# A change to a kernel

A Trainium2 kernel in Tile. Each change is traced through the code before it is run; then its result is given, and at the end why.

## The inputs

From the reference program:

~~~python
D_MODEL = 1024
BATCH = 1
SEQ = 1024
DEPTH = 1
MEM_LEN = 256
EPS = 1e-6
CHUNK = 64
SSD_D_INNER = D_MODEL
SSD_HEAD_DIM = 64
SSD_HEADS = SSD_D_INNER // SSD_HEAD_DIM
SSD_GROUPS = 2
SSD_STATE = 128
SSD_CONV = 4
SSD_CONV_CH = SSD_D_INNER + 2 * SSD_GROUPS * SSD_STATE
DT_MIN = 1e-3
DT_MAX = 1e-1
GLA_HEADS = 4
GLA_DK = D_MODEL // 2
GLA_DV = D_MODEL
GLA_HEAD_K = GLA_DK // GLA_HEADS
GLA_HEAD_V = GLA_DV // GLA_HEADS
GLA_GATE_RANK = 16
GLA_TAU = 16.0
XATTN_HEADS = 4
XATTN_HEAD_DIM = D_MODEL // XATTN_HEADS
D_FF = -((-8 * D_MODEL) // (3 * 256)) * 256
IN_SIZES = (SSD_D_INNER, SSD_CONV_CH, SSD_HEADS,
            GLA_DK, GLA_DK, GLA_DV, GLA_DV, GLA_GATE_RANK,
            D_MODEL, D_MODEL)
IN_WIDTH = sum(IN_SIZES)
kernel_name = "hybrid_ssd_gla_gated_merge_block"
~~~

The reference program's inputs, by name, type and shape:

~~~text
x: float32 [1, 1024, 1024]
mem: float32 [1, 256, 1024]
norm_mix: float32 [1, 1024]
w_in: float32 [1, 1024, 7712]
ssd_conv_w: float32 [1, 4, 1, 1536]
ssd_conv_b: float32 [1, 1536]
ssd_dt_bias: float32 [1, 16]
ssd_A_log: float32 [1, 16]
ssd_D: float32 [1, 16]
ssd_norm: float32 [1, 1024]
gla_w_a2: float32 [1, 16, 512]
gla_b_a: float32 [1, 512]
gla_norm: float32 [1, 256]
w_up_ssd: float32 [1, 1024, 1024]
w_up_gla: float32 [1, 1024, 1024]
w_o: float32 [1, 1024, 1024]
norm_xattn: float32 [1, 1024]
norm_mem: float32 [1, 1024]
w_xq: float32 [1, 1024, 1024]
w_xkv: float32 [1, 1024, 2048]
w_xo: float32 [1, 1024, 1024]
norm_ffn: float32 [1, 1024]
w_ffn_in: float32 [1, 1024, 5632]
w_ffn_out: float32 [1, 2816, 1024]
norm_final: float32 [1024]
~~~

## The kernel

This version passes the check below. Parts that the changes do not touch are left out, as marked.

~~~python
import math
from contextlib import ExitStack
import concourse.bass as bass
import concourse.tile as tile
from concourse import mybir
from concourse._compat import with_exitstack
from concourse.masks import make_identity
F32 = mybir.dt.float32
F32R = mybir.dt.float32r
I32 = mybir.dt.int32
AF = mybir.ActivationFunctionType
ALU = mybir.AluOpType
AX = mybir.AxisListType
P = 128
TOK = 1024
D = 1024
NB = D // P
HALF = TOK // 2
# ... lines 19 to 23 left out
CH = 128
# ... lines 25 to 30 left out
PRIO = 1000
# ... lines 32 to 55 left out
def block_kernel(ctx: ExitStack, tc: tile.TileContext, t: dict, out: bass.AP):
# ... lines 57 to 59 left out
    DVE, POOL = Meter(nc.vector, now, 0.06, 1.04e-3), Meter(nc.gpsimd, now, 0.08, 2.25e-3)
    def either(ap, slack=0.0):
        return POOL if POOL.after(ap) - slack < DVE.after(ap) else DVE
    def pool(name, bufs=1, space=None, stack=None):
        kw = {"reuse_waits": "tile"} if space is None else {"space": space}
        return (stack or ctx).enter_context(tc.tile_pool(name=name, bufs=bufs, **kw))
    cp = pool("const")
# ... lines 67 to 87 left out
    wos_d = dram("wos_d", 2 * D, HALF)
    ugs_d = dram("ugs_d", 2 * D, HALF)
    xqs_d = dram("xqs_d", 2 * D, HALF)
# ... lines 91 to 97 left out
    add = lambda e, o, a, b: e.tensor_tensor(o, a, b, ALU.add)
    sub = lambda e, o, a, b: e.tensor_tensor(o, a, b, ALU.subtract)
    mul = lambda e, o, a, b: e.tensor_tensor(o, a, b, ALU.mult)
    ahead = lambda: tc.high_priority(offset=AHEAD)
    pinned = tc.keep_in_program_order
    ALL = slice(0, HALF)
    half = lambda j: slice(j * HALF, (j + 1) * HALF)
# ... lines 105 to 113 left out
    sums = {"aux": pool("sa0", 2, stack=auxst)}
# ... lines 115 to 122 left out
    xt = [slot("op", name="xt") for _ in range(4)]
# ... lines 124 to 128 left out
    ident = cp.tile([P, P], F32, name="ident")
    make_identity(nc, ident)
    triu = cp.tile([P, P], F32, name="triu")
    ones = cp.tile([P, P], F32, name="ones")
    POOL.memset(ones, 1.0)
    POOL.affine_select(out=triu, in_=ones, pattern=[[1, P]], compare_op=ALU.is_ge, fill=0.0, base=0,
                       channel_multiplier=-1)
    mhalf = cp.tile([P, 8], F32, name="mhalf")
    POOL.memset(mhalf, -0.5)
    gcol, at = {}, 0
    cols = cp.tile([P, 2, 112], F32, name="cols")
# ... lines 140 to 157 left out
    dcol = cp.tile([P, NB], F32, name="dcol")
    dtb = cp.tile([P, NH], F32, name="dtb")
    alog = cp.tile([P, NH], F32, name="alog")
    dd = cp.tile([P, NH], F32, name="dd")
# ... lines 162 to 164 left out
    def rsqrt(o, v, scale):
        DVE.tensor_scalar(o, v, scale, EPS, ALU.mult, ALU.add)
        POOL.tensor_tensor(o, o, mhalf[:, :o.shape[1]], ALU.pow)
# ... lines 168 to 170 left out
    def split(src, hi, lo, e=None, neg=False, pin=lambda x: x):
        if neg:
            pin(ACT.activation(hi, src, AF.Copy, scale=-1.0))
            pin(DVE.scalar_tensor_tensor(lo, src, -1.0, hi, ALU.mult, ALU.subtract))
        else:
            pin(ACT.activation(hi, src, AF.Copy))
            pin(sub(e or DVE, lo, src, hi))
    def wring():
        return [wp.tile([P, 640], F32R, name=n, tag=n, bufs=3)[:, :528] for n in ("whi", "wlo")]
    class Operands:
        PLAN = {"B11": (((0, 0),), (0, 0), None),
                "B21": (((1, 0),), (1, 0), None),
                "T1": (((0, 1),), (0, 0), (sub, (0, 1), (0, 0))),
                "B22": (((1, 1),), (1, 1), None),
                "T2": ((), (0, 0), (sub, (1, 1), (0, 0))),
                "T3": ((), (0, 1), (sub, (1, 1), (0, 1))),
                "T4": ((), (1, 0), (sub, (1, 0), (0, 0)))}
        def __init__(s, hb, kh, first=None, key="op", swap=0, last_key=None, order=None):
            s.B, s.kh, s.key, s.done, s.swap = {}, kh, key, 0, swap
            s.order = order or tuple(s.PLAN)
            s.last_key = last_key or key
            s.steps = s.build(hb, kh, first or (lambda *a: None))
        def upto(s, n):
            while s.done < min(n, 7 * s.kh):
                next(s.steps)
                s.done += 1
        def __getitem__(s, name):
            s.upto((s.order.index(name) + 1) * s.kh)
            return s.B[name]
        def build(s, hb, kh, first):
            blk = hb if callable(hb) else lambda: hb
            for name in s.order:
                new, of, comb = s.PLAN[name]
                o = s.B[name] = [slot(s.last_key if name == "T4" else s.key, (P, kh, HALF), F32R, name=name + x) for x in "hl"]
                for k in range(kh):
                    q = lambda ij: blk()[ij[0] * kh + k][:, half(ij[1] ^ s.swap)]
# ... lines 207 to 212 left out
    class Unit:
# ... lines 214 to 217 left out
        def load(s):
            if s.raw is None:
# ... lines 220 to 223 left out
        def left(s, name):
            A11, A12, A21, A22 = s.a(0, 0), s.a(0, 1), s.a(1, 0), s.a(1, 1)
            e = s.e or either(A11, 2.0)
            if name in ("T1", "T2") and s.S1 is None:
                s.S1 = sums[s.side].tile([P, s.kh, P], F32, name="sa", tag="sa", bufs=2)
                add(e, s.S1, A21, A22)
            if name in ("T2", "B22") and s.S2 is None:
                s.S2 = sums[s.side].tile([P, s.kh, P], F32, name="sa", tag="sa", bufs=2)
                sub(e, s.S2, s.S1, A11)
            if name == "B22":
                sub(s.e or either(A11, 2.0), A12, A12, s.S2)
            elif name == "T3":
                sub(e, A21, A11, A21)
# ... lines 237 to 239 left out
        def q(s, i, j):
            return s.o[:, i, half(j)]
# ... lines 242 to 244 left out
        def step(s, name, B, cs=ALL, again=False):
            s.load()
            kh = s.kh
            if name == "B11":
                s.banks, s.swap, s.u = {}, B.swap, False
# ... lines 250 to 258 left out
            xh, xl = B[name]
# ... lines 260 to 271 left out
        def evac(s, name, p, cs):
            q = lambda i, j: s.q(i, j ^ s.swap)[:, cs]
            with ahead():
# ... lines 275 to 278 left out
                elif name == "T1":
                    add(DVE, q(1, 1), p, q(1, 0))
                elif name in ("B22", "T2"):
                    add(DVE, q(0, 1), p, q(0, 1) if s.u else q(1, 0))
                elif name == "T3":
                    add(DVE, q(1, 1), p, q(1, 1))
                else:
                    add(DVE, q(1, 0), p[:, cs], q(1, 0))
            s.done(name, cs)
        def done(s, name, cs=ALL):
# ... lines 289 to 292 left out
            if ij and cs == ALL:
                s.fin(ij[0], ij[1] ^ s.swap)
    class PartUnit(Unit):
# ... lines 296 to 298 left out
        def evac(s, name, p, cs):
# ... lines 300 to 302 left out
            if name == "B21":
                get(0, 0)
                with ahead():
                    add(DVE, q(0, 0), p, b(0, 0))
                return s.done(name)
            super().evac(name, p, cs)
            for ij in {"T1": ((1, 1),), "B22": ((0, 1), (1, 0))}.get(name, ()):
                get(*ij)
                add(either(p), q(*ij), q(*ij), b(*ij))
    lag = [1]
    posts = {}
    def settle(*key):
        k = key if key else next(iter(posts), None)
# ... lines 316 to 324 left out
    def group(units, B, then=(), nxt=None, frm=6, products=7, order=None):
# ... lines 326 to 329 left out
        for n, name in enumerate((order or (CHAIN if many > 1 else SPACED))[:products]):
            for x, u in enumerate(units):
                u.step(name, B)
                if many > 1:
                    B.upto((n + 1) * B.kh - (-(x + 1) * B.kh // many))
# ... lines 335 to 345 left out
    def run(main, *rest, prio=0):
        owed = [0.0] * len(rest)
        for _ in main:
            for i, (g, rate) in enumerate(rest):
                owed[i] += rate
                while owed[i] >= 1.0:
                    owed[i] -= 1.0
                    with tc.high_priority(offset=prio):
                        next(g, None)
    def waiting(g, n):
        for _ in range(n):
            yield
        for _ in g:
            yield
    def chain(gs):
        for g in gs:
            yield from g
    def drain(g):
        for _ in g:
            pass
    def singles(units, B, then=()):
        for u, nxt in zip(units, list(units[1:]) + [None]):
            yield from group([u], B, [nxt] if nxt else then)
    def store_rows(dst, func=None):
        def mk(base):
            def post(i, j, ap):
                if func is not None:
                    ACT.activation(ap, ap, func)
                SP.dma_start(dst[base + i * P:base + (i + 1) * P, half(j)], ap)
            return post
        return mk
    def weight_sums(todo):
        jobs = []
        for A, d, n, k0 in todo:
            put = lambda m, d=d, n=n, k0=k0, kn=A.shape[2]: (
                d[(m * n + k0) * P:(m * n + k0 + kn) * P].rearrange("(k p) c -> p k c", p=P))
            q = {(i, j): A[j][:, :, half(i)] for i in range(2) for j in range(2)}
            jobs.append([(put(0), q[1, 0], 0), (put(2), q[0, 0], 0), (put(0), q[1, 1], 1), (put(2), q[1, 0], 1),
                         (put(1), put(0), 0), (put(3), q[0, 1], 0), (put(1), q[0, 0], 1), (put(3), put(1), 1)])
        for step in zip(*jobs):
            for o, a, more in step:
                kn = o.shape[1]
                for c in (slice(0, kn // 2), slice(kn // 2, kn)) if more and kn > 3 else (slice(0, kn),):
                    if more:
                        pinned(POOL.dma_start(o[:, c], a[:, c], accum_op=ALU.add))
                    else:
                        pinned(POOL.dma_start(o, a))
                    yield
    def w_in_units(c0, n, mk):
        return [Unit(t["w_in"], 0, c0 + 256 * u, post=mk(256 * u)) for u in range(n)]
    class Stats:
        def __init__(s, pl, tag="sq", bufs=1):
# ... lines 398 to 404 stand in the diff
                ACT.activation(dst, ap, AF.Square)
            else:
                q = s.pl.tile([P, HALF], F32, name="sq", tag=s.tag, bufs=s.bufs)[:, cs]
                ACT.activation(q, ap, AF.Square)
# ... lines 409 to 415 stand in the diff
            for n, c in enumerate(cs):
                PE.matmul(p[:, c:c + 1], s.sum[:, (4 * j + c) * P:(4 * j + c + 1) * P], ones[:, :1], start=True,
                          stop=s.rest is None)
                if s.rest is not None:
                    PE.matmul(p[:, c:c + 1], s.rest[:, n * P:(n + 1) * P], ones[:, :1], start=False, stop=True)
            s.rest = None
            with ahead():
                rsqrt(s.r[:, 4 * j + cs[0]:4 * j + cs[-1] + 1], p[:, cs[0]:cs[-1] + 1], 1.0 / D)
        def rows(s, j, pin=lambda x: x):
            p = bank()
            spread(p, s.r[:, 4 * j:4 * j + 4], 4, pin)
            ACT.activation(s.sum[:, half(j)], p, AF.Copy)
    kv_raw, kv_bank = {}, [acc]
    def load_kv_w(c0, parts=(0,), between=None):
        x = kv_raw[c0] = slot("op", (P, NB, 256), name="raw")
        n = NB // len(parts)
        for k in parts:
            SP.dma_start(x[:, k:k + n], t["w_xkv"][k * P:(k + n) * P, c0:c0 + 256].rearrange("(k p) c -> p k c", p=P))
            if between and k == 0:
                between()
    kv_cols = list(range(D, 2 * D, 256)) + list(range(0, D, 256))
    load_kv_w(kv_cols[0], range(0, NB, 4), lambda: load_x(0))
    load_x(1)
    load_kv_w(kv_cols[1])
    load_x(2)
    load_x(3)
    load_kv_w(kv_cols[2])
    load_kv_w(kv_cols[3])
    hs = [slot("aux", name="hs") for _ in range(4)]
    blocks = lambda ss: [b[:, i] for b in ss for i in range(2)]
    hb = blocks(hs)
    xr = cp.tile([P, NCH], F32, name="xr")
    mss = cp.tile([P, 2], F32, name="mss")
# ... lines 449 to 453 left out
    for k in range(NB):
# ... lines 455 to 457 left out
        ACT.activation(mh[:, k], p[:, :MEM], AF.Copy, scale=col("norm_mem", k))
        DVE.scalar_tensor_tensor(ml[:, k], p[:, :MEM], col("norm_mem", k), mh[:, k], ALU.mult, ALU.subtract)
# ... lines 460 to 467 left out
    def kv_unit(c0):
# ... lines 469 to 492 left out
        for i in range(2):
            if c0 < D:
                mul(DVE, s[:, i], pa[i][:, :256], mbc)
            else:
                ACT.activation(s[:, i], pa[i][:, :256], AF.Copy, scale=mss[:, i:i + 1])
# ... lines 498 to 501 left out
    def x_steps():
        for j in range(2):
            for c in range(4 * j, 4 * j + 4):
                v = wide(xt[c // 2][:, c % 2])
                if c % 2:
                    DVE.scalar_tensor_tensor(hs[2][:, :, HALF:], v, 1.0, v, ALU.mult, ALU.mult, accum_out=xr[:, c:c + 1])
# ... lines 508 to 513 left out
            ACT.activation(rbc[:, half(j)], p, AF.Copy)
            yield
            for k in range(NB):
# ... lines 517 to 523 left out
                DVE.scalar_tensor_tensor(hb[k][:, half(j)], xs[:, k % 4], col("norm_mix", k), rbc[:, half(j)], ALU.mult,
                                         ALU.mult)
                if k % 4 == 3:
                    SP.dma_start(xT_d[(k - 3) * P:(k + 1) * P, half(j)].rearrange("(k p) s -> p k s", p=P), xs)
                yield
    B = Operands(hb, 4)
# ... lines 530 to 542 left out
    def v_steps():
        for pr in range(2):
# ... lines 545 to 549 left out
            def vfin(i, j, ap):
                SP.dma_start(v_d[half(j), 512 * pr + 256 * i:512 * pr + 256 * i + 256]
                             .rearrange("(a p) c -> p a c", p=P), ap[:, :, :256])
                POOL.tensor_copy(small[:, 4 * j:4 * j + 4, 8 * i:8 * i + 8], ap[:, :, 256:])
            sa = vp.tile([P, 4, HW], F32, name="vsa", tag="vsa")
            for n, name in enumerate(CHAIN):
                parts = []
                with ahead():
                    if name == "T1":
                        add(DVE, sa, A21, A22)
                    elif name == "B22":
                        sub(DVE, sa, sa, A11)
                        sub(DVE, A12, A12, sa)
                    elif name == "T2":
                        sub(DVE, A21, A11, A21)
# ... lines 565 to 570 left out
                xh, xl = B[name]
                if n == 5 and pr == 0:
                    load_v(1, (0,))
                if n in (0, 2, 4):
                    pa = [acc()[:, :HW] for _ in range(4)]
                for a4 in range(4):
# ... lines 577 to 585 left out
                    with ahead():
# ... lines 587 to 590 left out
                        else:
                            ij = ((1, 1), (0, 1), (0, 1), (1, 1), (1, 0))[n - 2]
                            add(DVE, g(*ij), p, g(*ij) if n > 3 else g(1, 0))
                    B.upto((n + 1) * B.kh + a4 + 1)
# ... lines 595 to 598 left out
    kvg = chain(kv_unit(c) for c in kv_cols)
    xg = x_steps()
    load_v(0)
    next(xg)
    for n in range(12):
        next(kvg)
        if n == 3:
            mem_scale()
        for _ in range(2):
            next(xg, None)
        if n > 3:
            B.upto(n - 3)
    drain(xg)
# ... lines 612 to 617 left out
    run(vg, (kvg, 1.2))
# ... lines 619 to 630 left out
    def conv(u, unit):
# ... lines 632 to 635 left out
        for i in range(2):
# ... lines 637 to 639 left out
            ACT.activation(c, row, AF.Identity, scale=tap(3), bias=col("conv_b", b))
            for m in range(3):
                s_ = 3 - m
                DVE.scalar_tensor_tensor(c[:, s_:], row[:, :TOK - s_], tap(m), c[:, s_:], ALU.mult, ALU.add)
# ... lines 644 to 649 left out
    def ssd_prep():
# ... lines 651 to 653 left out
        add(DVE, xb, dt_t, bc(dtb))
# ... lines 655 to 657 left out
        ACT.activation(e, e, AF.Exp, scale=-1.0)
        ACT.activation(l, e, AF.Ln, bias=1.0)
        DVE.tensor_scalar(q, e, -0.25, 1.0 / 3.0, ALU.mult, ALU.add)
        mul(DVE, q, q, e)
        DVE.tensor_scalar(q, q, -1.0, 0.5, ALU.mult, ALU.add)
        mul(DVE, q, q, e)
        DVE.tensor_scalar(q, q, -1.0, 1.0, ALU.mult, ALU.add)
# ... lines 665 to 667 left out
        DVE.scalar_tensor_tensor(dtv, xb, 0.0, l, ALU.max, ALU.add)
        a = gp.tile([P, NCH, NH], F32, name="adt", tag="adt")
        DVE.scalar_tensor_tensor(a, dtv, -1.0, bc(ea), ALU.mult, ALU.mult)
        for i in range(2):
            POOL.tensor_copy(dcol[i * 64:(i + 1) * 64], dd[i * 64:(i + 1) * 64].rearrange("p (j a) -> p a j", a=2)[:, i])
# ... lines 673 to 682 left out
        sub(DVE, dec, p3[:, :P], cs)
# ... lines 684 to 686 left out
    def gla_prep():
# ... lines 688 to 691 left out
        sub(DVE, wa2[32:48], w3[32:48], wa2[32:48])
# ... lines 693 to 695 left out
        sub(DVE, a3[:, :, 16:32], a1_t, a3[:, :, 0:16])
# ... lines 697 to 700 left out
        POOL.memset(keep, 1.0)
        for c in range(NCH):
            POOL.memset(keep[:, c * CH:c * CH + 1], 0.0)
# ... lines 704 to 710 left out
        for h in range(4):
            x, y = xs[h], ys[h]
            for j in range(2):
                p = bank()
                PE.matmul(p, wa2[:, h * P:(h + 1) * P], a1T[:, half(j)], start=True, stop=True)
                ACT.activation(x[:, half(j)], p, AF.Identity, bias=col("b_a", h))
            ACT.activation(y, x, AF.Abs)
            yield
            ACT.activation(y, y, AF.Exp, scale=-1.0)
            yield
        for h in range(4):
            x, y = xs[h], ys[h]
            if h == 0:
                lb = gp.tile([P, 1], F32, name="lb", tag="lb")
                ACT.activation(lb, ys[3][:, TOK - 1:], AF.Copy, scale=0.0, bias=1.0)
            ACT.activation(y, y, AF.Ln, bias=lb)
            yield
            pinned(DVE.scalar_tensor_tensor(x, x, 0.0, y, ALU.min, ALU.subtract))
            yield
            pinned(DVE.tensor_tensor_scan(y, keep, x, 0.0, ALU.mult, ALU.add))
# ... lines 731 to 733 left out
            pinned(sub(DVE, xv, yv, bm.to_broadcast([P, NCH, CH])))
            SP.dma_start(bd_d[h * P:(h + 1) * P, :], x)
            POOL.tensor_copy(ebm[:, h], bm.rearrange("p c o -> p (c o)"))
            POOL.tensor_copy(ebl[:, h], bl.rearrange("p c o -> p (c o)"))
            POOL.tensor_copy(ewl[:, h], xv[:, :, CH - 1:CH].rearrange("p c o -> p (c o)"))
            yield
        for e in (ebm, ebl, ewl):
            ACT.activation(e, e, AF.Exp, scale=1.0 / TAU)
# ... lines 742 to 745 left out
    ru = w_in_units(R0, 4, store_rows(sr_d))
    qk = w_in_units(Q0, 2, store_rows(q_d)) + w_in_units(K0, 2, store_rows(k_d))
    gs = w_in_units(GS0, 4, store_rows(gs_d))
    gg = w_in_units(GG0, 4, store_rows(gg_d))
    prep = chain([ssd_prep(), gla_prep()])
    run(singles(zu, B, xu[:1]), (prep, 1.0))
    drain(prep)
# ... lines 753 to 758 left out
    for g in range(2):
        POOL.memset(state[g], 0.0)
    dt_h = dtv.rearrange("p c h -> p (c h)")
    class SSD:
# ... lines 763 to 790 left out
        def decay(s):
            s.e = sp_.tile([P, GH, CH], F32, name="e", tag="e", bufs=2)
            for h in range(GH):
                ACT.activation(s.e[:, h], s.csb[:, h], AF.Relu, bias=cs[:, s.i0 + h:s.i0 + h + 1], scale=-1.0)
            ACT.activation(s.e, s.e, AF.Exp, scale=-1.0)
            ACT.activation(s.csb, s.csb, AF.Exp)
            s.xc = sp_.tile([P, GH, 64], F32, name="xc", tag="xc", bufs=1)
            mul(POOL, s.xc, s.xd, s.heads(dec, 64))
# ... lines 799 to 802 left out
        def scan(s):
# ... lines 804 to 815 left out
            mul(POOL, st, st, s.heads(ec, 64))
            s.pst = p
        def update(s):
            st = state[s.g]
            pinned(add(DVE, st, s.pst.rearrange("p (h d) -> p h d", d=64), st))
        def gate(s):
            s.y = sp_.tile([P, 4, CH], F32, name="y", tag="y", bufs=3)
            for k in range(4):
                DVE.scalar_tensor_tensor(s.y[:, k], s.L[:, k], dcol[:, s.g * 4 + k:s.g * 4 + k + 1],
                                         s.py[:, k * P:(k + 1) * P], ALU.mult, ALU.add)
            mul(POOL, s.y, s.y, s.L[:, 4:8])
        def square(s):
            s.sq = sp_.tile([P, 4, CH], F32, name="sq", tag="sq", bufs=1)
            pinned(ACT.activation(s.sq, s.y, AF.Square))
        def sum(s):
            sq = s.sq
            s.rd = sp_.tile([P, CH], F32, name="rd", tag="rd", bufs=2)
            pinned(add(DVE, sq[:, 0:2], sq[:, 0:2], sq[:, 2:4]))
            add(DVE, s.rd, sq[:, 0], sq[:, 1])
# ... lines 835 to 844 left out
    def ssd_steps():
# ... lines 846 to 848 left out
        for _ in range(1):
# ... lines 850 to 853 left out
        for _ in range(7):
            yield
        for i in range(n + 2):
# ... lines 857 to 872 left out
                z.stat()
            if b:
                b.decay()
            if c:
                c.load_cs()
            if a:
                a.update()
            for _ in range(3 if i == 0 else 1):
                yield
            if a:
                a.square()
                yield
    it = [SSD(c, g) for c in range(NCH) for g in range(2)]
    cvp = pool("conv", 1, stack=st2)
    pend = iter(())
    for n, u in enumerate(XU):
        run(group([xu[n]], B, (xu + ru)[n + 1:n + 2]), (pend, 1.0))
        drain(pend)
        pend = conv(u, xu[n])
        if n == 2:
            it[0].csb = sl_.tile([P, GH, CH], F32, name="xz", tag="xz", bufs=3)
            it[0].fetch_cs()
        if n == 4:
            it[0].load()
    drain(pend)
    st2.close()
    sp_ = pool("ssd", 1, stack=st3)
# ... lines 900 to 908 stand in the diff
    gl = pool("gla", 1, stack=st4)
    S = gl.tile([P, 4, 256], F32, name="S", tag="S")
    POOL.memset(S, 0.0)
    attm = [gl.tile([P, 4, CH], F32, name=f"attm{i}", tag=f"attm{i}") for i in range(2)]
    for i in range(2):
        POOL.memset(attm[i], 0.0)
    tri_i = triu.bitcast(I32)
    class GLA:
        def __init__(s, c):
            s.c, s.tk = c, slice(c * CH, (c + 1) * CH)
        def load_qk(s):
            s.qk = gl.tile([P, 8, CH], F32, name="qk", tag="qk", bufs=3)
            for i, d in enumerate((q_d, k_d)):
                SP.dma_start(s.qk[:, 4 * i:4 * i + 4], d[:, s.tk].rearrange("(k p) s -> p k s", p=P))
        def load(s):
            tk = s.tk
            s.bd = gl.tile([P, 4, CH], F32, name="bd", tag="bd", bufs=2)
            SP.dma_start(s.bd, bd_d[:, tk].rearrange("(k p) s -> p k s", p=P))
            s.v = gl.tile([P, D], F32, name="v", tag="v", bufs=2)
            SP.dma_start(s.v, v_d[tk, :])
        def decay(s):
            e = gl.tile([P, 4, CH], F32, name="e", tag="e", bufs=1)
            ACT.activation(e, s.bd, AF.Exp, scale=1.0 / TAU)
            DVE.scalar_tensor_tensor(s.qk[:, 0:4], s.qk[:, 0:4], QSC, e, ALU.mult, ALU.mult)
            ACT.activation(s.bd, s.bd, AF.Exp, scale=-1.0 / TAU)
            mul(DVE, s.qk[:, 4:8], s.qk[:, 4:8], s.bd)
        def attend(s):
            pa, pk = bank(), bank()
            for h in range(4):
                PE.matmul(pa[:, h * P:(h + 1) * P], s.qk[:, 4 + h], s.qk[:, h], start=True, stop=True)
                PE.transpose(pk[:, h * P:(h + 1) * P], s.qk[:, 4 + h], ident)
# ... lines 940 to 943 left out
        def start(s):
            s.sm = gl.tile([P, 4, 256], F32, name="sm", tag="sm", bufs=1)
            for h in range(4):
                DVE.tensor_scalar(s.sm[:, h], S[:, h], ebm[:, h, s.c:s.c + 1], None, ALU.mult)
        def scan(s):
            c = s.c
            for h2 in range(2):
# ... lines 951 to 954 left out
                for h in (2 * h2, 2 * h2 + 1):
                    DVE.tensor_scalar(S[:, h], S[:, h], ebl[:, h, c:c + 1], None, ALU.mult)
                    DVE.scalar_tensor_tensor(S[:, h], pu[:, (h % 2) * 256:(h % 2) * 256 + 256], ewl[:, h, c:c + 1],
                                             S[:, h], ALU.mult, ALU.add)
        def out(s):
            po = [bank(), bank()]
            ov = lambda h: po[h // 2][:, (h % 2) * 256:(h % 2) * 256 + 256]
            for h in range(4):
                PE.matmul(ov(h), s.am[:, h], s.v[:, h * 256:(h + 1) * 256], start=True, stop=False)
                PE.matmul(ov(h), s.qk[:, h], s.sm[:, h], start=False, stop=True)
# ... lines 965 to 969 left out
            for h in range(4):
                ACT.activation(s.o[:, h], ov(h), AF.Copy, scale=ss[:, h:h + 1])
        def norm(s):
            for a in range(2):
# ... lines 974 to 977 left out
                ACT.activation(s.qk.rearrange("p (b a) s -> p a b s", a=2)[:, a], p.rearrange("p (b s) -> p b s", s=CH),
                               AF.Copy)
            SP.dma_start(yg_d[:, s.tk].rearrange("(k p) s -> p k s", p=P), s.qk)
    def gla_steps():
        it = [GLA(c) for c in range(NCH)]
        it[0].load_qk()
        it[0].load()
        it[1].load_qk()
        it[1].load()
        yield
        it[0].decay()
        it[0].start()
        yield
        it[0].attend()
        yield
        for i, a in enumerate(it):
            b = it[i + 1] if i + 1 < len(it) else None
            c = it[i + 2] if i + 2 < len(it) else None
            a.out()
            yield
            if c:
                c.load_qk()
            a.scan()
            yield
            if b:
                b.decay()
                b.start()
            yield
            a.norm()
            yield
            if b:
                b.attend()
            if c:
# ... lines 1011 to 1019 stand in the diff
    open_slots("m", 4, st5)
    rp = pool("res", 6, stack=st5)
    ysg_d = dram("ysg_d", D, TOK)
    def load_blocks(src, row0, n, key="m"):
        r = []
        for k in range(n // 2):
            b = slot(key, name="in")
            SP.dma_start(b, src[row0 + 2 * k * P:row0 + (2 * k + 2) * P, :].rearrange("(i p) s -> p i s", p=P))
            r.append(b)
        return r
    def quad(src, base, i, j):
        q = rp.tile([P, HALF], F32, name="ga", tag="ga")
        SP.dma_start(q, src[base + i * P:base + (i + 1) * P, half(j)])
        return q
    HOME = ("aux", "aux", "m", "m")
    JS = (0, 1)
    class Wide:
        SEQ = ("B11", "T1", "B22", "T2", "B21", "T3", "T4")
        LEFT = {"B11": (0, 0), "B21": (0, 1), "T1": 0, "B22": 3, "T2": 1, "T3": 2, "T4": (1, 1)}
        COMB = {"T1": (sub, (0, 0), (0, 0), (0, 1)), "T2": (add, (0, 0), (1, 1), (0, 0)),
                "T3": (sub, (0, 1), (1, 1), (0, 1)), "T4": (sub, (1, 0), (0, 0), (1, 0))}
        RIGHT = {"B11": (0, 0), "B22": (1, 1), "B21": (1, 0), "T1": (0, 0), "T2": (0, 0), "T3": (0, 1), "T4": (1, 0)}
        OUT = {"B11": (0, 0), "T1": (1, 1), "B22": (0, 1), "T2": (0, 1), "B21": (0, 0), "T3": (1, 1), "T4": (1, 0)}
        def __init__(s, W, sums_d, post, keys, side, base=None, scale=1.0, two=None):
            s.W, s.sums_d, s.post, s.keys, s.side, s.base, s.scale = W, sums_d, post, keys, side, base, scale
            s.two = two or (lambda ap: DVE)
            s.q, s.raw, s.ops, s.keep, s.chain = {}, [], [], {}, None
        def quad(s, i, j):
            if (i, j) not in s.q:
                s.q[i, j] = slot("op", (P, 4, HALF), name="rq")
            return s.q[i, j]
        def load(s, n):
            while len(s.raw) < min(n, 7):
                src = s.LEFT[s.SEQ[len(s.raw)]]
                if isinstance(src, tuple):
                    i, j = src
                    w = s.W[half(j), half(i)]
                else:
                    w = s.sums_d[half(src), :]
                r = slot(s.keys[len(s.raw)], (P, 4, HALF), name="wr")
                pinned(SP.dma_start(r, w.rearrange("(k p) c -> p k c", p=P)))
                s.raw.append(r)
        def home(s, i, j):
            if (i, j) not in s.keep:
                k = s.keep[i, j] = slot(s.side[len(s.keep)], (P, 4, HALF), name="wk")
                if s.base is not None:
                    pinned(SP.dma_start(k, s.base[half(i), half(j)].rearrange("(u p) c -> p u c", p=P)))
            return s.keep[i, j]
        def prep(s, n, pin=None):
            pin = pin or (lambda x: x)
            while len(s.ops) < min(n, 14):
                m, kp = divmod(len(s.ops), 2)
                s.load(m + 1)
                name, c = s.SEQ[m], slice(2 * kp, 2 * kp + 2)
                x = [slot("op", (P, 2, 2, HALF), F32R, name="ws") for _ in range(2)]
                with ahead():
                    if name in s.COMB:
                        f, *q = s.COMB[name]
                        o, a, b = (s.quad(*ij)[:, c] for ij in q)
                        f(s.two(o), o, a, b)
                    split(s.raw[m][:, c], x[0][:, 0], x[0][:, 1], pin=pin)
                    split(s.quad(*s.RIGHT[name])[:, c], x[1][:, 0], x[1][:, 1], neg=name == "T2", pin=pin)
                s.ops.append(x)
# ... lines 1083 to 1088 stand in the diff
                    DVE.scalar_tensor_tensor(o, p, -s.scale if i else s.scale, o, ALU.mult, ALU.add)
                elif first:
                    ACT.activation(o, p, AF.Copy, scale=-1.0 if i else 1.0)
                elif name == "T3":
                    sub(DVE, o, o, p)
                elif name != "T4":
                    add(DVE, o, p, o)
                if not first:
                    s.post(i, j, u, o)
        def steps(s):
            x = 0
            for m, name in enumerate(s.SEQ):
                if name in ("B11", "T1", "B21"):
                    banks = [(acc if name == "B11" else bank)() for _ in range(4)]
                    if name == "B11":
                        s.chain = banks
                elif name in ("T2", "T3", "T4"):
                    banks = s.chain
                fresh = name in ("B11", "T1", "B21")
                if s.base is not None:
                    for z in s.SEQ[m:m + 2]:
                        s.home(*s.OUT[z])
                for kp in range(2):
                    s.load(m + 3)
                    s.prep(x + 3)
                    w, b = s.ops[x]
                    for u in range(4):
                        for k in range(2):
                            for n, (a, c) in enumerate(((0, 0), (0, 1), (1, 0))):
                                PE.matmul(banks[u], w[:, a, k, u * P:(u + 1) * P], b[:, c, k],
                                          start=fresh and kp + k + n == 0, stop=kp + k == 2 and n == 2,
                                          skip_group_check=True)
                    x += 1
                    if kp:
                        for u in range(4):
                            s.evac(name, u, banks[u])
                    yield
# ... lines 1126 to 1156 left out
    def into(slots_, k, j, src, e=None, neg=False):
        x = hl(slots_, k)
        split(src, x[:, 0, half(j)], x[:, 1, half(j)], e, neg)
    def dense(no, ins, post, pre=lambda o, j: None, js=JS, left=left):
        todo = [(o, j) for o in range(NB) for j in (js if o + 1 < NB else js[::-1])]
        got = [pre(*x) for x in todo[:2]]
        for n, (o, j) in enumerate(todo):
# ... lines 1164 to 1169 left out
            for k in range(NB):
                for a, b in ((0, 0), (0, 1), (1, 0)):
                    PE.matmul(p, w[:, a, k], ins[k][:, b, half(j)], start=m == 0, stop=m == 3 * NB - 1)
# ... lines 1173 to 1178 left out
    def fetch(src, dst, gain=None):
        for k in range(NB):
            x = hl(dst, k)
            raw = x[:, 1].bitcast(F32)
            SP.dma_start(raw, src[k * P:(k + 1) * P, :])
            if gain:
                ACT.activation(x[:, 0], raw, AF.Copy, scale=col(gain, k))
                DVE.scalar_tensor_tensor(x[:, 1], raw, col(gain, k), x[:, 0], ALU.mult, ALU.subtract)
            else:
                ACT.activation(x[:, 0], raw, AF.Copy)
                sub(DVE, x[:, 1], raw, x[:, 0])
            yield
    def fetch_gated(src, gate_src, dst):
        for k in range(NB):
            for j in range(2):
                q = dst.quad(k // 4, j)[:, k % 4]
                SP.dma_start(q, src[k * P:(k + 1) * P, half(j)])
                g = quad(gate_src, k * P, 0, j)
                ACT.activation(g, g, AF.Silu)
                DVE.scalar_tensor_tensor(q, q, col("gla_norm", k % 2), g, ALU.mult, ALU.mult)
                yield
    get_ys = fetch(ys_d, i_ys, "ssd_norm")
    for n, _ in enumerate(group(gg[3:], B)):
        if n == 0:
            left.load(1)
        for _ in range(2):
            next(get_ys, None)
        if n == 4:
            left.upto(1)
# ... lines 1208 to 1214 stand in the diff
    todo_g = [(gs_d, o) for o in range(NB)]
    got_g = []
    def gate(src, o, j):
        n = o
        while len(got_g) < min(n + 3, len(todo_g)):
            x = len(got_g)
            d, r = todo_g[x]
            if x % 5 < 2:
                got_g.append([gates[:, x % 5, half(i)] for i in range(2)])
                SP.dma_start(gates[:, x % 5], d[r * P:(r + 1) * P, :])
            else:
                got_g.append([y[:, :HALF].bitcast(F32) for y in wring()])
                for i in range(2):
                    SP.dma_start(got_g[-1][i], d[r * P:(r + 1) * P, half(i)])
        return got_g[n][j]
    def gated(g, p):
        ACT.activation(g, g, AF.Tanh, scale=0.5)
# ... lines 1232 to 1266 stand in the diff
        SP.dma_start(h1_d[o * P:(o + 1) * P, half(j)], q)
        put_xq(o, j, q, col("norm_xattn", o))
        s1.take(j, q)
    wo = Wide(t["w_o"], wos_d, post_wo, ("aux",) * 7, ("m", "m", "m", "aux"), xT_d, 0.5)
    def wide_side(x, n, m, pin=None):
        for _ in range(n):
            yield
        x.load(1)
        for _ in range(m):
            yield
        x.load(2)
        yield
        x.prep(1, pin)
        yield
        x.prep(2, pin)
        yield
    def residual(store, stats, gain, put, scale=1.0):
        def post(o, j, p, q):
            DVE.scalar_tensor_tensor(q, p, scale, q, ALU.mult, ALU.add)
            SP.dma_start(store[o * P:(o + 1) * P, half(j)], q)
            put(o, j, q, col(gain, o))
            stats.take(j, q)
        return post
# ... lines 1290 to 1302 stand in the diff
        pinned(SP.dma_start(es[0], kT_d[h * 256:(h + 1) * 256, :].rearrange("(i p) m -> p i m", p=P)))
        pinned(SP.dma_start(es[1], vm_d[:, h * 256:(h + 1) * 256].rearrange("(i p) c -> p i c", p=P)))
        return es
    def split_kv(es, pin=lambda x: x):
        h_ = slot("op" if kv else "m", (P, 2, 4, 256), F32R, name="kvhl")
        for i in range(2):
            pin(ACT.activation(h_[:, 0, 2 * i:2 * i + 2], es[i], AF.Copy))
            pin(sub(DVE, h_[:, 1, 2 * i:2 * i + 2], es[i], h_[:, 0, 2 * i:2 * i + 2]))
        kv.append(h_)
    def load_kv(h):
        split_kv(fetch_kv(h))
    xsc = cp.tile([P, NCH], F32, name="xsc")
    def xq_side():
        for _ in range(2):
            yield
        s1.close(0)
        s1.close(1)
        DVE.tensor_scalar(xsc, s1.r, XSC, None, ALU.mult)
        yield
        ex1 = cp.tile([P, 1], F32, name="ex1")
        ACT.activation(ex1, xsc[:, :1], AF.Exp, scale=0.0)
        yield
    def kv_side():
        for _ in range(2):
            yield
        es = fetch_kv(0)
        for _ in range(9):
            yield
        split_kv(es, pinned)
# ... lines 1332 to 1336 left out
    run(xq.steps(), (xq_side(), 1.0), (kv_side(), 1.0), (waiting(next_left(), 12), 1.0))
    u_xo_stats = Stats(rp)
    class Att:
        def __init__(s, h, j):
            s.h, s.j = h, j
        def score(s, a2):
            kvh, kvl = kv[s.h][:, 0], kv[s.h][:, 1]
            q = [i_q[2 * s.h + i][:, :, half(s.j)] for i in range(2)]
# ... lines 1345 to 1357 left out
            mx = cp.tile([P, 2], F32, name="mx", tag="mx", bufs=3)
            DVE.tensor_reduce(mx, pv, AX.X, ALU.max)
            c0 = 4 * s.j + 2 * a2
            DVE.scalar_tensor_tensor(mx, mx, -1.0, xsc[:, c0:c0 + 2], ALU.mult, ALU.mult)
            sm = cp.tile([P, 2], F32, name="sm", tag="sm", bufs=3)
            for a in range(2):
                ACT.activation(s.e[:, 2 * a2 + a], pv[:, a], AF.Exp, bias=mx[:, a:a + 1],
                               scale=xsc[:, c0 + a:c0 + a + 1], accum_out=sm[:, a:a + 1])
            DVE.reciprocal(sm, sm)
            for a in range(2):
                DVE.tensor_scalar(s.e[:, 2 * a2 + a], s.e[:, 2 * a2 + a], sm[:, a:a + 1], None, ALU.mult)
# ... lines 1369 to 1409 left out
    for u in range(D_FF // 256):
        def gpost(i, j, ap):
            mul(either(ap), ap, ap, rbc2[:, half(j)])
            ACT.activation(ap, ap, AF.Silu)
            mul(either(ap), ap, ap, rbc2[:, half(j)])
        gate = Unit(t["w_ffn_in"], 0, 256 * u, post=gpost, key="aux")
        up = Unit(t["w_ffn_in"], 0, D_FF + 256 * u, key="m")
        def upost(i, j, ap, u=u, g=gate, v=up, have=set(), did=set()):
            o = g.q(i, j)
            mul(either(ap), o, o, ap)
            have.add((u, i, j))
            def put(name, src):
                r0 = (CHAIN.index(name) * KP + u) * P
                SP.dma_start(act_d[r0:r0 + P, :], src)
                did.add((u, name))
            for name, need, mk in (
                    ("B11", ((0, 0),), None), ("B21", ((1, 0),), None), ("B22", ((1, 1),), None),
                    ("T1", ((0, 1), (0, 0)), lambda: (sub, v.q(0, 1), g.q(0, 0), g.q(0, 1))),
                    ("T2", ((1, 1), "T1"), lambda: (add, v.q(0, 0), g.q(1, 1), v.q(0, 1))),
                    ("T3", ((1, 1), (0, 1)), lambda: (sub, v.q(1, 1), g.q(1, 1), g.q(0, 1))),
                    ("T4", ((1, 0), "T2"), lambda: (sub, v.q(1, 0), v.q(0, 0), g.q(1, 0)))):
                if (u, name) in did or not all((u, x) in did if isinstance(x, str) else (u, *x) in have for x in need):
                    continue
                if mk:
                    f, d, x, y = mk()
                    f(either(ap), d, x, y)
# ... lines 1436 to 1444 left out
    def put_xo(o, j, q, g):
        ACT.activation(b_xo[o][:, half(j)], q, AF.Copy, scale=g)
    B = Operands(b_xo, 4, order=("B11", "T1", "B21", "B22", "T2", "T3", "T4"))
    for n, _ in enumerate(dense(0, i_xo, residual(h2_d, u_xo_stats, "norm_ffn", put_xo), quad_of(h1_d), js=(1, 0), left=left_xo)):
        if n >= 8:
            B.upto(n - 7)
# ... lines 1451 to 1454 left out
    def ffn_side():
        for _ in range(2):
# ... lines 1457 to 1460 left out
        for _ in range(2):
            yield
        u_xo_stats.rows(0, pinned)
        yield
        u_xo_stats.rows(1, pinned)
# ... lines 1466 to 1471 left out
    fq = lambda u, i, j: f_o[u][:, i, half(j)]
# ... lines 1473 to 1475 left out
    def stream(n_raw, n_ops):
        while len(raws) < min(n_raw, len(todo)):
# ... lines 1478 to 1480 left out
            if isinstance(src, tuple):
                i, j = src
                w = t["w_ffn_out"][256 * k:256 * (k + kn), half(i)].rearrange("(k j p) c -> j p k c", j=2, p=P)[j]
# ... lines 1484 to 1498 left out
    def fpost(u, i, j, pairs=(0, 1)):
        if j not in yt:
            yt[j] = [slot("op", name="yt") for _ in range(2)]
# ... lines 1502 to 1512 left out
    def finish(j, cs=range(4)):
        s3.close(j, cs)
        for c in cs:
            o = yt[j][c // 2][:, c % 2]
            r = s3.r[:, 4 * j + c:4 * j + c + 1]
            if c == 3 and j == 0:
                ACT.activation(o[:, 256:], o[:, 256:], AF.Copy, scale=r)
                DVE.tensor_scalar(o[:, :256], o[:, :256], r, None, ALU.mult)
            elif c % 2:
                ACT.activation(o, o, AF.Copy, scale=r)
            else:
                DVE.tensor_scalar(o, o, r, None, ALU.mult)
            SP.dma_start(out[(4 * j + c) * P:(4 * j + c + 1) * P, :], o)
    def h2(u, i, j):
        return quad(h2_d, i * HALF + u * P, 0, j)
    def fold(u, i, j):
        q = fq(u, i, j)
        h = h2(u, i, j)
        (sub if i else add)(either(q), q, h, q)
    def fevac(name, u, p, cs=ALL):
        q = lambda i, j: fq(u, i, j)
        later = lambda i, j, f: fposts.append((f, (u, i, j)))
        with ahead():
            if name == "B11":
                evacs.append(ACT.activation(q(1, 0), p, AF.Copy))
            elif name == "B21":
                add(DVE, q(0, 0), p, h2(u, 0, 0))
                later(0, 0, fpost)
            elif name == "T1":
                add(DVE, q(1, 1), p, q(1, 0))
                later(1, 1, fold)
            elif name == "B22":
                add(DVE, q(0, 1), p, q(1, 0))
                later(0, 1, fold)
                later(1, 0, fold)
            elif name == "T2":
                add(DVE, q(0, 1), p, q(0, 1))
                later(0, 1, fpost)
            elif name == "T3":
                sub(DVE, q(1, 1), q(1, 1), p)
                later(1, 1, fpost)
            else:
                sub(DVE, q(1, 0)[:, cs], q(1, 0)[:, cs], p[:, cs])
    def some(n, name):
        due = [x for x in fposts if x[0] is fold or name not in ("T1", "B22")][:n]
# ... lines 1558 to 1560 left out
    def piece(x, k0, kn, p, u, fresh, cs=ALL):
# ... lines 1562 to 1566 left out
    run(group(gu[0], B, gu[1], order=B.order), (side, 1.0))
    w_down = t["w_ffn_out"].rearrange("(k j p) c -> j p k c", j=2, p=P)
    last_sums = chain(weight_sums([(w_down[:, :, k:min(k + 3, KP)], down_d, KP, k)]) for k in range(0, KP, 3))
    for u in range(1, len(gu)):
        gate, up = gu[u]
        last = u + 1 == len(gu)
        run(group([gate], B, () if last else gu[u + 1][:1]), (last_sums, 0.4))
        for n, _ in enumerate(group([up], B, () if last else gu[u + 1][1:])):
            if n == 2:
                next(last_sums, None)
# ... lines 1577 to 1579 left out
    drain(last_sums)
    gains = [rp.tile([P, HALF], F32, name="ga", tag="ga") for _ in range(2)]
    for i in range(2):
        pinned(SP.dma_start(gains[i], t["norm_final"][half(i)].partition_broadcast(P)))
    f_o += [slot(x, name="o") for x in HOME]
    banks, done_1, evacs = None, [], []
    for x, (n, k, kn) in enumerate(todo):
# ... lines 1587 to 1592 left out
        if name in ("B11", "T1", "T2") and k == 0:
            banks = [(bank if name == "T1" else acc)() for _ in range(4)]
        fresh = name in ("B11", "T1", "T2")
        cs = slice(0, 256) if n == 6 else ALL
# ... lines 1597 to 1622 left out
_INS = ['x', 'mem', 'norm_mix', 'w_in', 'ssd_conv_w', 'ssd_conv_b', 'ssd_dt_bias', 'ssd_A_log', 'ssd_D', 'ssd_norm',
        'gla_w_a2', 'gla_b_a', 'gla_norm', 'w_up_ssd', 'w_up_gla', 'w_o', 'norm_xattn', 'norm_mem', 'w_xq', 'w_xkv',
# ... lines 1625 to 1643 left out
~~~

## The check

Each version is built for the chip and then run in the instruction-level simulator with its race detector on. The run must end, and the outputs must be finite and agree with the reference within bounds. A version can fail by a data race, a semaphore race, a deadlock, NaN or inf, wrong values, a read of memory that it has not written, or a refusal by the build. The simulator fills memory that was never written with NaN and refuses most reads of bytes that still belong to an earlier tile. Tile gives a tile its slot at its first write; tiles of one tag take their slots in the order in which the code first writes them, while other ready work may be reordered; a deadlock over slots is found when the kernel is built.

## Change 1, to the kernel above

~~~diff
--- before.py
+++ after.py
@@ -398,7 +398,7 @@
             s.pl, s.tag, s.bufs = pl, tag, bufs
             s.sum = pl.tile([P, TOK], F32, name="ssum", tag="ssum", bufs=1)
             s.r = cp.tile([P, NCH], F32, name="rstd", tag="rstd", bufs=2)
-            s.n, s.rest, s.e = [0, 0], None, None
+            s.n, s.rest = [0, 0], None
         def take(s, j, ap, cs=ALL, last=False):
             dst = s.sum[:, half(j)][:, cs]
             if s.n[j] == 0:
@@ -409,7 +409,7 @@
                 if last:
                     s.rest = q
                 else:
-                    add(s.e or either(q), dst, dst, q)
+                    add(either(q), dst, dst, q)
             s.n[j] += 1
         def close(s, j, cs=range(4)):
             p = bank()
@@ -900,9 +900,9 @@
     ssd = ssd_steps()
     def dense_sums(*todo):
         return weight_sums([(t[w].rearrange("(j k p) c -> j p k c", j=2, p=P), d, 4, 0) for w, d in todo])
-    wsums = dense_sums(("w_up_gla", ugs_d), ("w_o", wos_d))
+    wsums = dense_sums(("w_up_gla", ugs_d))
     with tc.manual_schedule(engines={mybir.EngineType.PE}):
-        run(singles(ru + qk + gs[:2], B, gs[2:3]), (ssd, 80 / 70), (waiting(wsums, 0), 0.25), prio=PRIO)
+        run(singles(ru + qk + gs[:2], B, gs[2:3]), (ssd, 80 / 70), (waiting(wsums, 14), 0.25), prio=PRIO)
     drain(ssd)
     st3.close()
     st4 = ExitStack()
@@ -1011,9 +1011,8 @@
                 c.load()
             yield
     gla = gla_steps()
-    run(singles(gs[2:] + gg[:3], B, gg[3:]), (gla, 8 * 5 / 30), (wsums, 0.27), prio=PRIO)
+    run(singles(gs[2:] + gg[:3], B, gg[3:]), (gla, 8 * 5 / 30), (wsums, 0.3), prio=PRIO)
     drain(gla)
-    drain(wsums)
     st4.close()
     st_early.close()
     st5 = ExitStack()
@@ -1083,6 +1082,8 @@
         def evac(s, name, u, p):
             i, j = s.OUT[name]
             o = p if name == "T4" and s.base is None else s.home(i, j)[:, u]
+            if o is not p:
+                recent[0] = o
             first = name in ("B11", "T1", "B22")
             with ahead():
                 if s.base is not None:
@@ -1208,7 +1209,6 @@
     settle_all()
     sums["m"] = pool("sa2", 2, stack=st5)
     s1 = Stats(rp, "ga", 6)
-    s1.e = POOL
     def quad_of(src):
         return lambda o, j: quad(src, o * P, 0, j)
     gates = slot("m", (P, 2, TOK), name="gates")
@@ -1232,35 +1232,36 @@
         DVE.scalar_tensor_tensor(g, g, 1.0, p, ALU.add, ALU.mult)
     def post_ys(o, j, p, g):
         gated(g, p)
+        recent[0] = g
         SP.dma_start(ysg_d[o * P:(o + 1) * P, half(j)], g)
-    gg, ysg = [], {}
+    gg = []
     def fetch_gg(n):
         while len(gg) < n:
             g = slot("m", name="gg")
             SP.dma_start(g, gg_d[2 * len(gg) * P:2 * (len(gg) + 1) * P, :].rearrange("(i p) s -> p i s", p=P))
-            ACT.activation(g, g, AF.Tanh, scale=0.5)
+            for j in range(2) if len(gg) > 1 else (ALL,):
+                v = g if j is ALL else g[:, :, half(j)]
+                ACT.activation(v, v, AF.Tanh, scale=-0.5 if j == 0 else 0.5)
             gg.append(g)
-    def fetch_ysg(i, j):
-        for u in range(4):
-            ysg[i, j, u] = quad(ysg_d, (4 * i + u) * P, 0, j)
     def post_yg(i, j, u, c):
         g, q = gg[2 * i + u // 2][:, u % 2, half(j)], wo.quad(i, j)[:, u]
-        DVE.scalar_tensor_tensor(g, g, 1.0, c, ALU.add, ALU.mult)
-        (sub if (i, j) == (1, 0) else add)(POOL, q, ysg[i, j, u], g)
+        DVE.scalar_tensor_tensor(q, g, -1.0 if (i, j) == (1, 0) else 1.0, c, ALU.add, ALU.mult)
+        pinned(POOL.dma_start(q, ysg_d[(4 * i + u) * P:(4 * i + u + 1) * P, half(j)], accum_op=ALU.add))
     def yg_side():
         yield
         fetch_gg(3)
         yield
         fetch_gg(4)
         yield
-        yield
-        yield
-        fetch_ysg(0, 1)
-        for x in ((0, 0), (1, 1), (1, 0)):
-            for _ in range(3 if x == (0, 0) else 2):
-                yield
-            fetch_ysg(*x)
-        yield
+    mark = cp.tile([P, 1], F32, name="mark")
+    recent = [None]
+    def paced(sums, plan):
+        for n in plan:
+            if n:
+                pinned(POOL.tensor_copy(mark, recent[0][:, :1]))
+            for _ in range(n):
+                next(sums, None)
+            yield
     ug = Wide(t["w_up_gla"], ugs_d, post_yg, ("aux", "aux") + ("op",) * 5, ("aux",) * 3)
     def post_wo(i, j, u, q):
         o = 4 * i + u
@@ -1290,13 +1291,18 @@
     xq = Wide(t["w_xq"], xqs_d, lambda i, j, u, p: into(i_q, 4 * i + u, j, p, neg=(i, j) == (1, 0)), ("m", "m", "aux", "aux", "m", "aux", "aux"), ("m", "m", "aux"))
     def put_xq(o, j, q, g):
         ACT.activation(xq.quad(o // 4, j)[:, o % 4], q, AF.Copy, scale=g)
+    wosums, xqsums = dense_sums(("w_o", wos_d)), dense_sums(("w_xq", xqs_d))
+    PLAN0 = (0,) * 12 + (1, 1, 0, 1)
+    PLAN1 = (0, 2) * 4 + (0, 1) * 3
+    PLAN2 = (0, 2) * 5 + (0, 1) * 2
     run(dense(0, i_ys, post_ys, lambda o, j: gate(gs_d, o, j)), (fetch_gated(yg_d, sr_d, ug), 1.0),
-        (wide_side(ug, 8, 4, pinned), 1.0))
+        (wide_side(ug, 8, 4, pinned), 1.0), (paced(chain([wsums, wosums]), PLAN0), 1.0))
+    drain(wsums)
     fetch_gg(1)
-    run(ug.steps(), (yg_side(), 1.0), (wide_side(wo, 9, 2), 1.0))
-    wsums = dense_sums(("w_xq", xqs_d))
-    run(wo.steps(), (wide_side(xq, 7, 2), 1.0), (wsums, 1.0))
-    drain(wsums)
+    run(ug.steps(), (yg_side(), 1.0), (wide_side(wo, 9, 2), 1.0), (paced(wosums, PLAN1), 1.0))
+    drain(wosums)
+    run(wo.steps(), (wide_side(xq, 7, 2), 1.0), (paced(xqsums, PLAN2), 1.0))
+    drain(xqsums)
     kv = []
     def fetch_kv(h):
         es = [rp.tile([P, 2, 256], F32, name="ga", tag="ga") for _ in range(2)]
~~~

### Trace

1. The diff by hunk.
- `Stats`: the field `s.e` goes; the running add in `take` uses `either(q)`. Tile `ssum`.
- `wsums` covers only `("w_up_gla", ugs_d)`; it starts behind `waiting(wsums, 14)`.
- The GLA run feeds `wsums` at 0.3, and `drain(wsums)` after it is removed.
- `Wide.evac` records `recent[0] = o` when `o` is not PSUM.
- `s1.e = POOL` goes.
- `post_ys` records `recent[0]`; `fetch_gg` scales Tanh by half; `fetch_ysg` goes; `post_yg` writes `q` and a POOL DMA accumulates `ysg_d` rows into it; `mark`, `recent` and `paced` are new.
- `wosums` and `xqsums` are new generators on `wos_d` and `xqs_d`; three plans pace them through the dense, `ug` and `wo` runs.

2. `Stats`. The only printed uses of `s.e` on a `Stats` object are the removed ones. `either(q)` gives DVE or POOL, both able to add SBUF tiles. Nothing stays behind.

3. `dense_sums(("w_up_gla", ugs_d))` passes one tuple, so `todo` holds one pair and `for w, d in todo` unpacks it. `A.shape[2]` is 4, and `put(m)` covers rows `m*512` to `m*512+511` of a 2048-row scratch. Of eight steps, four have `more` and `kn` 4, so they split in two: 4 + 8 = 12 yields per weight.

4. How far does `wsums` get? The group's yield line is not printed. At seven yields per unit, the first run has 70 main trips: 17 advances, 14 of them waiting, so 3 DMAs. The second has 35 trips at 0.3, about 10 advances, which reaches the twelfth DMA. At six per unit, 60 and 30 trips give about 1 and 9, leaving about two.

5. Could `ug` read `ugs_d` too early? `wide_side(ug, 8, 4, pinned)` reaches `x.load(2)` late in the dense run; that reads `half(0)`, which is `put(0)`, complete after four DMAs. `half(3)` comes at `load(3)` in `ug.steps`, after `drain(wsums)`. Both counts of step 4 put the four DMAs first.

6. `post_yg` signs. Old: `ysg ± (tanh + 1)*c`, minus at (1,0). New: `len(gg) > 1` holds for tiles 2 and 3, which are i = 1. There j = 0 uses -0.5, giving -tanh, and `(-tanh - 1)*c` is the negated term. Tiles 0 and 1 take `(ALL,)`; `ALL == 0` is false, so scale 0.5. All four quadrants agree with the old algebra.

7. The accumulating DMA. `q` is F32 SBUF and `ysg_d` is DRAM. The Trainium skill's DMA page says per-element accumulate needs the GpSimd queue, and warns about another access of the same bytes while it is pending. `POOL.dma_start` meets the first; the vector write of `q` before it and the split after it are tracked accesses of one tile, which Tile orders.

8. `mark` and `recent`. The first non-zero entry of `PLAN0` is the thirteenth, long after early `post_ys` calls set `recent[0]`. In `ug`, the second yield follows `evac("B11")`, which sets it to `home(0,0)[:, 3]`, just written by ACT. Source and destination are [P,1] F32 SBUF, legal on GpSimd; `if o is not p` keeps PSUM out.

9. Is `wosums` still alive in the `ug` run? The dense run is handed
`(paced(chain([wsums, wosums]), PLAN0), 1.0)`.
The chain object has no name; only the `paced` frame holds it, and `paced` itself is held only by `run`'s `rest`. `chain` is
`for g in gs: yield from g`.
`dense` has 16 work items; its yield line is not printed, but the plan's 16 entries and `fetch_gated`'s 16 yields fit one each. Entries 13, 14 and 16 take one item each. With `wsums` exhausted, all three come from `wosums`; with two left over, the third does. Either way the chain ends suspended inside `yield from wosums`.

10. When `run` returns, `rest` is dropped, `paced` is finalised and the chain's last reference goes. Python closes a suspended generator on finalisation, and closing one suspended in `yield from g` also closes `g`, even though the name `wosums` still refers to it. Does any line prevent this? `waiting` uses a plain `for _ in g: yield`, which leaves `g` open, so the earlier `wsums` hand-over survives. `prep`, `kvg` and `last_sums` are chains held by names. This one is neither.

11. After that, `paced(wosums, PLAN1)` calls `next(sums, None)` on a closed generator and gets None on all 11 tries: marks are issued, no DMA. `drain(wosums)` is an empty loop. It looks like the backstop but traces nothing.

12. State of `wos_d` in the three-item case: item 1 copies A21 to `put(0)`; item 2 copies A11 to `put(2)`; item 3 adds A22 to the first two blocks of `put(0)`. Rows 512–1023 (`put(1)`) and 1536–2047 (`put(3)`) get no write. In the one-item case only `put(0)` holds anything.

13. Readers. `wide_side(wo, 9, 2)` calls `load(2)`, so T1 reads `half(0)`, which is incomplete: wrong but at least written. Then `wo.steps` at m = 0 calls `s.load(3)`: SEQ[2] is B22, LEFT 3, so
`w = s.sums_d[half(3), :]`
reads rows 1536–2047, never written. T2 later reads `half(1)`, also unwritten. The simulator has NaN there.

14. Should step 4's counts be lower still, with three or more `wsums` items left, the close would hit `wsums` instead: `drain(wsums)` would be empty and `ug` would read incomplete `ugs_d`. That branch fails the same way.

15. `xqsums` in the `wo` run: passed directly, no chain. `paced` calls `next` on it, so dropping `paced` leaves it open, and `drain(xqsums)` finishes its 12 items. `PLAN2` totals 12. `xq` at `load(2)` reads `half(0)` after at least four items (its tenth or eleventh trip follows several pairs). Sound.

16. Weighing. The gate rewrite, the accumulating DMA and the pacing copies hold. The closed generator is fixed by Python's semantics, independent of the schedule. The forecast is that `wo` loads rows of `wos_d` that nothing wrote: a read of never-written memory, with NaN as its consequence.

Verdict before the run: it reads memory that it has not written, or goes out of bounds (chance of passing: 6 in 100).

### Result

The version produced NaN or inf.

~~~text
NonfiniteError: wos_d_82 has 262144 nan elements, 100%
~~~

## Trying a fix

Steps 9 to 13 found it. The message's `wos_d_82`, 262144 NaN, 100%, is one whole 512 by 512 quarter, fitting `half(3)`, which step 13 names. A repair can keep the chain alive past `run`; naming it at the hand-over leaves the `chain` helper alone. Other printed chains have names.

~~~diff
--- before.py
+++ after.py
@@ -1296,6 +1296,7 @@
     PLAN1 = (0, 2) * 4 + (0, 1) * 3
     PLAN2 = (0, 2) * 5 + (0, 1) * 2
+    upsums = chain([wsums, wosums])
     run(dense(0, i_ys, post_ys, lambda o, j: gate(gs_d, o, j)), (fetch_gated(yg_d, sr_d, ug), 1.0),
-        (wide_side(ug, 8, 4, pinned), 1.0), (paced(chain([wsums, wosums]), PLAN0), 1.0))
+        (wide_side(ug, 8, 4, pinned), 1.0), (paced(upsums, PLAN0), 1.0))
     drain(wsums)
     fetch_gg(1)
~~~

The local `upsums` keeps the chain suspended but open, so `wosums` continues in the `ug` run. `PLAN1` gives eight items before `load(2)` needs the four of `put(0)`, and `drain(wosums)` precedes `half(3)`. Up to eleven more DMAs now enter the POOL queue among the accumulates of `post_yg` and the marks; a slot cycle or a race there could now show. Their sources and targets are tracked and in program order, so a pass is likely. Chance of passing: 87 in 100.

The patched version passed the check.

The run bears out that keeping the chain alive suffices. It cures the fault, though it was not run on a chip, and gives up no hunk of the change; none of the other hunks was tested alone. For "eight items before `load(2)`": `PLAN1` gives nine by then, since `load(2)` comes on the twelfth trip and the tenth adds one. No other printed chain needs mending.

## Why change 1 failed

The deciding rule is Python's, at build time: closing a generator suspended in `yield from g` closes `g` too. The kernel before the change never passed its sums through `chain` here: `wsums` was one `weight_sums` generator that steps through both weights with `zip`. Its first `run` got it behind `waiting`, whose plain `for` leaves it open, the second got it directly, and it was drained by name. On a chip (not run) the missing DMAs are absent from the program, so `w_o` products would use whatever DRAM held.

The trace in hindsight. The forecast was right about the failure and its mechanism; its verdict named the read of unwritten memory, where the run reported the NaN that follows from it. Steps 9 to 13 decided it, and the pass of the patched version, which only keeps the chain alive, bears them out. Step 14 is false: for "three or more `wsums` items left" it says "That branch fails the same way". With exactly three left, the three calls issue items ten to twelve, so `ugs_d` is complete when `wsums` is closed, and `wosums` is never started, hence intact. Only four or more would lose items. The message does not settle the doubt of step 4, which rested on the left-out yield line: it shows only that the chain had reached `wosums`, so at most two `wsums` items remained.

To carry over. When a change hands a build-time generator to a temporary wrapper and resumes it later under its own name, check whether the wrapper uses `yield from`: dropping it while it is suspended there closes the inner generator, and a later drain silently emits nothing.
